# A change to a kernel

A Trainium2 kernel in raw Bass for eight cores. Each change is traced through the code before it is run; then its result is given, and at the end why.

## The inputs

From the reference program:

~~~python
D_MODEL = 1024
BATCH = 8
SEQ = 4096
DEPTH = 1
N_META = 16
BLOCK = 128
WINDOW = 128
HEAD_DIM = 64
A_HEADS = D_MODEL // 256
A_V_DIM = 2 * HEAD_DIM
A_WIDTH = A_HEADS * A_V_DIM
B_HEADS = D_MODEL // 128
B_KV_HEADS = max(1, B_HEADS // 4)
B_GROUP = B_HEADS // B_KV_HEADS
B_WIDTH = B_HEADS * HEAD_DIM
D_FF = -(-8 * D_MODEL // (3 * 256)) * 256
EPS = 1e-6
QA_W = A_HEADS * 2 * HEAD_DIM
KA_W = A_HEADS * 2 * HEAD_DIM
VA_W = A_WIDTH
QB_W = B_WIDTH
KB_W = B_KV_HEADS * HEAD_DIM
VB_W = B_KV_HEADS * HEAD_DIM
GATE_W = D_MODEL
PROJ_W = QA_W + KA_W + VA_W + QB_W + KB_W + VB_W + 2 * GATE_W
def setup_inputs(seed: int = 0) -> dict:
    key = jax.random.key(seed)
    ks = jax.random.split(key, 20)
    def w(k, shape, fan_in):
        return jax.random.normal(k, shape, jnp.float32) * (fan_in ** -0.5)
    def gain(k, shape):
        return 1.0 + 0.02 * jax.random.normal(k, shape, jnp.float32)
    return {
        "x": jax.random.normal(ks[0], (BATCH, SEQ, D_MODEL), jnp.float32),
        "meta_tokens": jax.random.normal(ks[1], (N_META, D_MODEL), jnp.float32),
        "norm_mix": gain(ks[2], (DEPTH, D_MODEL)),
        "w_in": w(ks[3], (DEPTH, D_MODEL, PROJ_W), D_MODEL),
        "lambda_q1": 0.1 * jax.random.normal(ks[4], (DEPTH, HEAD_DIM), jnp.float32),
        "lambda_k1": 0.1 * jax.random.normal(ks[5], (DEPTH, HEAD_DIM), jnp.float32),
        "lambda_q2": 0.1 * jax.random.normal(ks[6], (DEPTH, HEAD_DIM), jnp.float32),
        "lambda_k2": 0.1 * jax.random.normal(ks[7], (DEPTH, HEAD_DIM), jnp.float32),
        "subln_gain": gain(ks[8], (DEPTH, A_V_DIM)),
        "sink_logits": 0.5 * jax.random.normal(ks[9], (DEPTH, B_HEADS), jnp.float32),
        "w_branch_a": w(ks[10], (DEPTH, A_WIDTH, D_MODEL), A_WIDTH),
        "w_branch_b": w(ks[11], (DEPTH, B_WIDTH, D_MODEL), B_WIDTH),
        "w_out": w(ks[12], (DEPTH, D_MODEL, D_MODEL), D_MODEL),
        "norm_ffn": gain(ks[13], (DEPTH, D_MODEL)),
        "w_ff_gate": w(ks[14], (DEPTH, D_MODEL, D_FF), D_MODEL),
        "w_ff_up": w(ks[15], (DEPTH, D_MODEL, D_FF), D_MODEL),
        "w_ff_down": w(ks[16], (DEPTH, D_FF, D_MODEL), D_FF),
        "norm_final": gain(ks[17], (D_MODEL,)),
    }
~~~

## The kernel

This version passes the check below. Parts that the changes do not touch are left out, as marked.

~~~python
import numpy as np
import ml_dtypes
import concourse.bass as bass
import concourse.mybir as mybir
from concourse.bass_utils import run_bass_kernel_spmd
F32 = mybir.dt.float32
BF16 = mybir.dt.bfloat16
AF = mybir.ActivationFunctionType
ALU = mybir.AluOpType
AX = mybir.AxisListType
D = 1024
SEQ = 4096
NMETA = 16
L = SEQ + NMETA
DFF = 2816
PROJ_W = 4352
# ... lines 17 to 19 left out
SLOPE_B = [2.0 ** (-1.0 * (i + 1)) for i in range(8)]
NEG = -8.0 * 30000.0 * 16.0
# ... lines 22 to 28 stand in the diff
        self.nc = nc
        self.off = base
        self.limit = limit
        self.n = 0
    def alloc(self, name, shape, dt):
        nbytes = int(np.prod(shape[1:])) * (2 if dt == BF16 else 4)
        o = (self.off + 63) // 64 * 64
        assert o + nbytes <= self.limit, (name, o, nbytes, self.limit)
        self.off = o + nbytes
        self.n += 1
        return self.nc.alloc_sbuf_tensor_at(f"{name}_{self.n}", list(shape), dt, offset=o)
# ... lines 40 to 47 left out
        for qb in range(4):
# ... lines 49 to 63 left out
def first_order():
    jobs, order = [], []
    def job(kind, t, i, on):
        jobs.append(dict(j=len(jobs), kind=kind, t=t, i=i, on=on))
        order.append(("job", jobs[-1]))
    for kb in range(5):
        order.append(("turn", kb))
    for t in range(8):
# ... lines 72 to 75 left out
        job("KB", t, 0, "v")
        for i in range(4):
            job("V", t, i, "v")
# ... lines 79 to 90 stand in the diff
            job("KBm", t, 0, "a")
            job("Vm", t, 0, "v")
            job("VBm", t, 0, "v")
# ... lines 94 to 98 left out
def attention_items():
    tiles = []
    n = grp = nbias = 0
    for T in range(8):
        items = []
        for hi, h in enumerate(HEADS):
# ... lines 105 to 109 left out
            for gi, (gname, blocks) in enumerate(groups):
                for bi, blk in enumerate(blocks):
                    items.append(dict(br="A", n=n, T=T, h=h, kv=T * 4 + hi, gname=gname, blk=blk, first=(bi == 0),
                                      last=(bi == len(blocks) - 1), first_group=(gi == 0),
# ... lines 114 to 119 left out
        for i in range(4 * T, 4 * T + 4):
            kinds = [(-1, -1)] + ([(0, i - 1)] if i > 0 else []) + [(1, i)] + ([(2, i + 1)] if i < 31 else [])
            for ti, (ty, j) in enumerate(kinds):
                items.append(dict(br="B", n=n, T=T, i=i, ty=ty, blk=j, first=(ti == 0), last=(ti == len(kinds) - 1),
                                  grp=grp, rows=16 if ty < 0 else 128, bias=False, nb=nbias, head_start=False,
                                  tile_start=False))
# ... lines 126 to 130 left out
def kv_range(T, h):
    slope = SLOPE_A[h]
    blocks = ([j for j in range(0, 4 * T) if slope * (128.0 * (4 * T - j - 1) + 1.0) < THR] + list(range(4 * T, 4 * T + 4))
              + [j for j in range(4 * T + 4, 32) if slope * (128.0 * (j - 4 * T - 4) + 1.0) < THR])
# ... lines 135 to 149 stand in the diff
            for part in range(2):
                yield "W", T, blk, half, part
# ... lines 152 to 156 left out
        for sel in range(2):
            for part in range(2):
                yield "gu", T, f, sel, part
    for half in range(2):
        for blk in range(4):
            for k in range(6):
                yield "dn", T, half, blk, k
def ring_job(step):
# ... lines 165 to 170 stand in the diff
        return step[:4], step[4] == 0, step[4] == 1
    if k == "dn":
        return step[:4], step[4] == 0, step[4] == 5
# ... lines 174 to 176 left out
class Order:
    def __init__(self, tiles):
        self.tiles = tiles
        self.steps = []
        self.at = dict(pe=0.0, act=0.0, dve=0.0, pool=0.0)
        self.ready = {("q", 0): 20.0}
        self.bank = [0.0, 0.0]
        self.jobs = 0
        self.of = {}
        self.later = []
        self.done = set()
    def run(self, engine, need, cost):
        t = max([self.at[engine]] + [self.ready.get(n, 0.0) for n in need]) + cost
        self.at[engine] = t
        return t
    def claim(self, name):
        self.of[name] = self.jobs % 2
        self.jobs += 1
    def emit(self, st):
        self.steps.append(st)
        self.done.add(st if st[0] not in "sv" else (st[0], st[1]["n"]))
        k, rd = st[0], self.ready
# ... lines 199 to 220 left out
        elif k == "fin":
            T, h, kk = st[1:]
# ... lines 223 to 233 left out
        else:
            name, first, last = ring_job(st)
# ... lines 236 to 243 left out
            if k == "dn" and st[4] == 5:
                cost = 0.434
# ... lines 246 to 265 stand in the diff
                if half == 1:
                    self.later.append(("sq", T, blk))
# ... lines 268 to 272 left out
            elif k == "gu":
                T, f = st[1:3]
                self.bank[self.of["gu", T, f, 0]] = self.run("dve", [("tg", T, f)], 0.69) + 0.1
                self.bank[b] = rd["hid", T] = self.run("dve", ["job"], 0.69) + 0.1
            elif k == "dn":
                T, half, blk = st[1:4]
# ... lines 279 to 287 stand in the diff
            T, blk = st[1:]
            rd["sqa"] = self.run("act", [("W", T, blk)], 1.25) + 0.1
            rd["rs", T, blk] = self.run("pool", ["sqa"], 1.7) + 0.1
# ... lines 291 to 299 left out
        elif k == "fo":
            T, blk = st[1:]
            t = self.run("dve", [("fo", T, blk)], 1.3) + 0.1
            rd["lx", T + 1, blk] = t + 5.0
            if T < 7:
                self.later.append(("lx", T + 1, blk))
# ... lines 306 to 323 stand in the diff
            return [("hs", st[1], st[2])]
        if k == "gu" and st[2:] == (0, 0, 0):
            return [("mT", st[1])]
# ... lines 327 to 329 left out
    def may(self, st):
        k, done = st[0], self.done
        if k == "v":
            it = st[1]
            if it["br"] == "A" and it["last"] and it["first_group"]:
                return not any(x[0] == "fin" and x[3] < 2 for x in self.later)
            if it["br"] == "B" and it["last"] and it["i"] >= 2:
# ... lines 337 to 344 stand in the diff
            return hn == 0 or ("yt", (hn - 1) // 4, HEADS[(hn - 1) % 4]) in done
        elif k in ("yt", "bt"):
# ... lines 347 to 363 left out
    def when(self, st):
        k, rd = st[0], self.ready
        if k == "s":
            it = st[1]
            need = [("half", it["n"] - 1)] + ([("q", it["T"])] if it["tile_start"] else [])
# ... lines 369 to 377 left out
        elif k in ("rs", "fo", "lx"):
            need = [st]
        else:
            name, first, last = ring_job(st)
# ... lines 382 to 386 left out
    def build(self):
        att = []
        items = [it for tile in self.tiles for it in tile]
        for it in items:
# ... lines 391 to 396 left out
        for k, it in att:
# ... lines 398 to 400 left out
        for i, (k, it) in enumerate(att):
# ... lines 402 to 404 left out
        part = []
        for T in range(-1, 8):
# ... lines 407 to 459 left out
def ring_tables(steps):
    jobs = {}
    for st in steps:
        name, first, last = ring_job(st)
# ... lines 464 to 466 left out
    for st in steps:
        name, first, last = ring_job(st)
# ... lines 469 to 484 left out
def build_nc():
    nc = bass.Bass("TRN2", target_bir_lowering=False)
    def din(name, shape, dt=F32):
        return nc.dram_tensor(name, list(shape), dt, kind="ExternalInput").ap()
    x = din("x", [SEQ, D])
    meta = din("meta_tokens", [NMETA, D])
    w_in = din("w_in", [D, PROJ_W])
    w_ba = din("w_branch_a", [512, D])
    w_bb = din("w_branch_b", [512, D])
    w_out = din("w_out", [D, D])
    w_g = din("w_ff_gate", [D, DFF])
    w_u = din("w_ff_up", [D, DFF])
    w_d = din("w_ff_down", [DFF, D])
# ... lines 498 to 507 left out
    out = nc.dram_tensor("out", [SEQ, D], F32, kind="ExternalOutput").ap()
    w_scr = nc.dram_tensor("w_scr", [UNITS, 128, 2048], BF16, kind="Internal").ap()
    k_scr = nc.dram_tensor("k_scr", [4, 128, 4096], BF16, kind="Internal").ap()
# ... lines 511 to 517 stand in the diff
        return PS3[:, i, :]
    def bankb(i):
        return PSF.ap()[:, i * 512:(i + 1) * 512].bitcast(BF16)
    A = Arena(nc, SBUF_LO, SBUF_HI)
# ... lines 522 to 554 left out
    ybb = [A.alloc("ybb", [128, 512], BF16) for _ in range(2)]
    area_g = A.off + 2112
    A1 = Arena(nc, area_a, area_g)
# ... lines 558 to 595 stand in the diff
    accv = acc[:].rearrange("p (q s) c -> p q s c", s=2)
    def sem(name):
        return nc.alloc_semaphore(name)
    d_id, d_const, v_lam, a_lam, v_chain, p_ones = sem("d_id"), sem("d_const"), sem("v_lam"), sem("a_lam"), sem("v_chain"), sem("p_ones")
    d_xt = [sem(f"d_xt{i}") for i in range(4)]
    a_sq, p_rs, v_xs, t_tr, v_zh = sem("a_sq"), sem("p_rs"), sem("v_xs"), sem("t_tr"), sem("v_zh")
# ... lines 602 to 617 stand in the diff
    tiles = attention_items()
# ... lines 619 to 625 stand in the diff
    def oreg(s, qb):
        ri = qb * 2 + s
        return 3 + ri // 3, (ri % 3) * 129, ri
    def sbank(n, half):
        return (2 * n + half) % 3
    def rbank(name):
# ... lines 632 to 657 stand in the diff
            return [unit(st[1], "W", st[3], 0), unit(st[1], "W", st[3], 1)]
        if st[0] == "gu" and st[2] % 2 == 1 and st[4] == 1:
            return [unit(st[1], "gu", st[2], st[3])]
# ... lines 661 to 663 left out
    def program_tensor(pe):
        pe.wait_ge(d_id, 32)
        seen = set()
        for what, arg in order1:
            if what == "turn":
# ... lines 669 to 672 left out
                if kb >= 2:
                    pe.wait_ge(v_zh, kb - 1)
# ... lines 675 to 701 left out
            for c in range(8):
# ... lines 703 to 726 left out
                elif kind == "Q":
                    ins = pe.matmul(bank(b), lhsT=Wq[:, c, i * 128:(i + 1) * 128], rhs=Zt[t][:, c, :],
                                    start=(c == 0), stop=(c == 7))
                else:
# ... lines 731 to 737 stand in the diff
                on, count = ring_no[j - 2]["free"]
                if on == "a":
                    pe.wait_ge(a_free, count)
                else:
                    pe.wait_ge(v_free, count)
        def weights(u):
            pe.wait_ge(d_w[u % NW], 16 * (u // NW + 1))
            return Wr[u % NW]
        for st in steps:
# ... lines 747 to 755 left out
                if it["tile_start"]:
# ... lines 757 to 779 left out
            elif k == "v":
# ... lines 781 to 799 left out
                ins.then_inc(t_pv, 1)
            elif k == "yt":
# ... lines 802 to 807 left out
                ins.then_inc(t_job, 1)
            elif k == "bt":
                T, i = st[1:]
                claim(st)
                pe.wait_ge(v_g, [it["grp"] for it in tiles[T] if it["br"] == "B" and it["i"] == i][0] + 1)
                for cc in range(4):
# ... lines 814 to 827 stand in the diff
                T, f, br = st[1:]
                claim(st)
                w = weights(unit(T, "Y", f, br))
                if f == 0 and br == 0:
                    pe.wait_ge(v_free, max([freed(("yt", T, h)) for h in HEADS] +
# ... lines 833 to 836 left out
                ins.then_inc(t_job, 1)
            elif k == "W":
                T, blk, half, part = st[1:]
# ... lines 840 to 842 left out
                if blk == 0 and half == 0 and part == 0:
                    pe.wait_ge(p_m, 8 * (T + 1))
# ... lines 845 to 858 left out
            elif k == "gu":
                T, f, sel, part = st[1:]
# ... lines 861 to 871 left out
            elif k == "dn":
                T, half, blk, kk = st[1:]
# ... lines 874 to 876 left out
                nf = 4 if kk < 5 else 2
# ... lines 878 to 888 left out
    def program_scalar(act):
# ... lines 890 to 898 left out
        for what, arg in order1:
# ... lines 900 to 910 left out
                continue
# ... lines 912 to 923 stand in the diff
                               func=AF.Copy).then_inc(a_first, 1)
# ... lines 925 to 928 left out
        for st in steps:
            k = st[0]
            if k == "s":
                it = st[1]
                n, rows, T, blk = it["n"], it["rows"], it["T"], it["blk"]
                if n >= 2:
                    act.wait_ge(t_pv, n - 1)
                for half in range(2):
                    if it["bias"]:
                        act.wait_ge(v_b, 2 * it["nb"] + half + 1)
                    elif half == 0:
                        act.wait_ge(t_s, n + 1)
                    if it["br"] == "A" and it["gname"] != "diag":
                        h = it["h"]
                        col = h * 32 + (4 * T - blk) if it["gname"] == "below" else 128 + h * 32 + (blk - 4 * T - 4)
                        act.activation(out=Pt[n % 2][:, half, :], in_=PS3[:, sbank(n, half), :], func=AF.Exp, scale=0.125,
                                       bias=cst[:, col:col + 1]).then_inc(a_p, 1)
                    else:
# ... lines 947 to 959 stand in the diff
                act.wait_ge(v_free, freed(("W", T, blk, 1)))
# ... lines 961 to 967 left out
            elif k == "gu" and st[3] == 0 and st[4] == 1:
                T, f = st[1:3]
                act.wait_ge(t_job, ring[st[:4]]["j"] + 1)
                if T * 22 + f >= 2:
                    pT, pf = divmod(T * 22 + f - 2, 22)
                    act.wait_ge(v_free, freed(("gu", pT, pf, 1)))
                act.activation(out=tg[f % 2][:, :], in_=bank(rbank(st[:4])), func=AF.Tanh, scale=0.5).then_inc(a_tg, 1)
# ... lines 975 to 983 left out
    def program_vector(ve):
# ... lines 985 to 1046 left out
        for st in steps:
            k = st[0]
            if k == "s" and st[1]["bias"]:
                it = st[1]
                ve.wait_ge(t_s, it["n"] + 1)
                for s in range(2):
                    sb = PS3[:, sbank(it["n"], s), :]
                    off = 384 - 128 * (it["blk"] - 4 * it["T"])
# ... lines 1055 to 1101 left out
            elif k == "fin":
                T, h, kk = st[1:]
# ... lines 1104 to 1112 left out
                elif kk == 3:
                    ve.wait_ge(p_sq, hn + 1)
                    ve.tensor_reduce(out=ss4[:, 0, :], in_=t4[:, :, :], axis=AX.X, op=ALU.add).then_inc(v_ss, 1)
                elif kk == 4:
                    ve.wait_ge(p_ss, hn + 1)
                    if hn > 0:
                        ve.wait_ge(t_job, ring["yt", (hn - 1) // 4, HEADS[(hn - 1) % 4]]["j"] + 1)
                    for qb in range(4):
# ... lines 1121 to 1126 stand in the diff
                if T > 0:
                    ve.wait_ge(t_job, ring["Y", T - 1, 7, 1]["j"] + 1)
                ve.tensor_copy(out=yT[:, h, :], in_=bankb(rbank(st))[:, 0:512]).then_inc(v_free, 1)
            elif k == "bt":
                T, i = st[1:]
                ve.wait_ge(t_job, ring[st]["j"] + 1)
                ve.tensor_copy(out=yT[:, 4:8, (i % 4) * 128:(i % 4 + 1) * 128],
# ... lines 1134 to 1144 stand in the diff
                ve.wait_ge(t_job, ring[st[:4]]["j"] + 1)
                ve.wait_ge(d_x[blk], 16 * (T + 1))
                ve.scalar_tensor_tensor(out=h1[:, blk, half * 512:(half + 1) * 512], in0=bank(rbank(st[:4])), scalar=0.5,
                                        in1=h1[:, blk, half * 512:(half + 1) * 512], op0=ALU.mult, op1=ALU.add).then_inc(v_free, 1)
            elif k == "rs":
# ... lines 1150 to 1152 left out
                if m >= 2:
                    ve.wait_ge(t_job, ring["tr", (m - 2) // 4, (m - 2) % 4]["j"] + 1)
                ve.tensor_scalar(out=hsb[blk % 2][:, :], in0=h1[:, blk, :], scalar1=stt[:, blk, 2:3], scalar2=None,
                                 op0=ALU.mult).then_inc(v_hs, 1)
            elif k == "tr":
                T, blk = st[1:]
                pv = bankb(rbank(st)).rearrange("p (c t) -> p c t", t=128)
                ve.wait_ge(t_job, ring[st]["j"] + 1)
                ve.tensor_tensor(out=mT[:, :, blk * 128:(blk + 1) * 128], in0=pv[:, :, :],
                                 in1=gffn[:, :].unsqueeze(2).broadcast_to([128, 8, 128]), op=ALU.mult).then_inc(v_free, 1)
# ... lines 1163 to 1171 left out
            elif k == "dn" and st[4] == 5:
                T, half, blk = st[1:4]
# ... lines 1174 to 1181 left out
    def program_gpsimd(po):
# ... lines 1183 to 1192 left out
        po.dma_start(out=Wk[:], in_=w_in[:, 512:1024].rearrange("(c p) n -> p c n", p=128)).then_inc(d_wk, 16)
        def load_weights(k):
            if k == 0:
                po.dma_start(out=Wkvb[:], in_=w_in[:, 2048:2304].rearrange("(c p) n -> p c n", p=128)).then_inc(d_wkvb, 16)
            elif k == 1:
                po.dma_start(out=Wv[:], in_=w_in[:, 1024:1536].rearrange("(c p) n -> p c n", p=128)).then_inc(d_wv, 16)
            elif k == 2:
                po.dma_start(out=Wq[:], in_=w_in[:, 0:512].rearrange("(c p) n -> p c n", p=128)).then_inc(d_wq, 16)
            else:
                for g in range(2):
                    for r in range(4):
# ... lines 1204 to 1235 stand in the diff
            po.wait_ge(a_sq, kb + 1)
# ... lines 1237 to 1247 stand in the diff
            T, h = kv // 4, HEADS[kv % 4]
            b0, b1 = kv_range(T, h)
# ... lines 1250 to 1252 left out
        po.wait_ge(a_first, count1["a"])
        po.wait_ge(v_first, count1["v"])
# ... lines 1255 to 1281 stand in the diff
                if hn > 0:
                    po.wait_ge(v_y, hn)
# ... lines 1284 to 1288 left out
            elif k == "fin" and st[3] == 2:
# ... lines 1290 to 1292 left out
                po.tensor_tensor(out=yv4[:, :, :], in0=yv4[:, :, :], in1=t4[:, :, :], op=ALU.add).then_inc(p_chain, 1)
# ... lines 1294 to 1304 left out
            elif k == "fsq":
# ... lines 1306 to 1320 stand in the diff
                sp.wait_ge(v_xs, kb - 3)
            sp.dma_start(out=xt[kb % 4][:, :], in_=x[(kb - 1) * 128:kb * 128, :]).then_inc(d_xt[kb % 4], 16)
        sp.dma_start(out=xt[0][:16, :], in_=meta).then_inc(d_xt[0], 16)
        load_block(1)
        sp.dma_start(out=ident[:], in_=ident_d).then_inc(d_id, 16)
        load_block(2)
        sp.dma_start(out=gmix[:], in_=n_mix.rearrange("(c p) -> p c", p=128), allow_slow_non_contiguous=True).then_inc(d_id, 16)
# ... lines 1328 to 1337 left out
        for what, arg in order1:
# ... lines 1339 to 1346 left out
            if kind == "K" and i == 3:
# ... lines 1348 to 1353 stand in the diff
                sp.wait_ge(a_first, jb["done"])
                sp.dma_start(out=qa_scr[t], in_=qst[0][:]).then_inc(d_qst[0], 16)
            elif kind == "QB" and i == 3:
                sp.wait_ge(a_first, jb["done"])
                sp.dma_start(out=qb_scr[t], in_=qst[1][:]).then_inc(d_qst[1], 16)
        sp.wait_ge(t_first, NJ1)
        sp.wait_ge(a_first, count1["a"])
        sp.wait_ge(v_first, count1["v"])
# ... lines 1362 to 1420 stand in the diff
                load_x(T, blk)
            elif k == "fo":
                T, blk = st[1:]
# ... lines 1424 to 1433 stand in the diff
                        nu += 1
                        sp.wait_ge(t_u, nu)
                    else:
                        sp.wait_ge(t_job, ring[ring_job(st)[0]]["j"] + 1)
                    load_unit(u + NW)
        for blk in range(4):
            sp.wait_ge(d_out[blk], 16 * 8)
# ... lines 1441 to 1466 left out
~~~

## The check

Each version is built for the chip and then run in the instruction-level simulator with its race detector on. The run must end, and the outputs must be finite and agree with the reference within bounds. A version can fail by a data race, a semaphore race, a deadlock, NaN or inf, wrong values, a read of memory that it has not written, or a refusal by the build. The simulator fills memory that was never written with NaN and refuses most reads of bytes that still belong to an earlier tile. The race detector takes semaphore waits and drains, with what follows from them, as order. Queue order serves between TensorE's matmuls and transposes, except in the row-tile case below; on another engine it does not order a compute instruction's write after an earlier compute instruction's read, whatever the distance. It also counts as data races, when nothing orders them, two engines on one PSUM bank and 32-partition quadrant, reads included; two matmuls from different row tiles of one tiling mode into one bank and quadrant; and two Pool instructions in which different Q7 cores both read or both write the same 16 partitions, the cores being counted from each operand's start partition. A wait on an engine's compute instruction covers its earlier compute instructions. Most reads of SBUF or PSUM bytes last written under another tensor's name are refused, padding included.

## Change 1, to the kernel above

~~~diff
--- before.py
+++ after.py
@@ -22,7 +22,8 @@
 THR = 60.0
 HEADS = (3, 2, 1, 0)
 NW = 9
-UNITS = 42
+UNITS = 50
+NSG = 5
 SBUF_LO, SBUF_HI = 16512, 229344
 class Arena:
     def __init__(self, nc, base, limit):
@@ -79,12 +80,14 @@
             job("VB", t, i, "a")
             if i in (1, 3) and t < 7:
                 order.append(("turn", 6 + 4 * t + i // 2))
-        for h in range(4):
-            job("Q", t, h, "a")
+        if t == 0:
+            for h in range(4):
+                job("Q", t, h, "a")
         if t < 7:
             order.append(("turn", 8 + 4 * t))
-        for r in range(4):
-            job("QB", t, r, "a")
+        if t == 0:
+            for r in range(4):
+                job("QB", t, r, "a")
         if t == 0:
             for h in range(4):
                 job("Km", t, h, "a")
@@ -135,15 +138,21 @@
     return min(blocks), max(blocks) + 1
 def fill_steps(T):
     if T < 0:
-        for t in range(8):
-            for f in range(8):
-                for br in range(2):
-                    for part in range(2):
-                        yield "G", t, f, br, part
-        yield ("gates_done",)
+        for t in range(1, 8):
+            for i in range(8):
+                for part in range(2):
+                    yield "Q", t, i, part
         return
+    ahead = NSG - 1
+    for f in range(ahead):
+        for br in range(2):
+            for part in range(2):
+                yield "G", T, f, br, part
     for f in range(8):
         for br in range(2):
+            if f + ahead < 8:
+                for part in range(2):
+                    yield "G", T, f + ahead, br, part
             yield "Y", T, f, br
     for blk in range(4):
         for half in range(2):
@@ -165,6 +174,8 @@
     k = step[0]
     if k == "G":
         return step[:4], step[4] == 0, step[4] == 1
+    if k == "Q":
+        return step[:3], step[3] == 0, step[3] == 1
     if k == "W":
         return step[:4], step[4] == 0, step[4] == 1
     if k == "gu":
@@ -246,20 +257,20 @@
             rd["job"] = self.run("pe", ["bank"] + self.needs(st), cost) + 0.15
             if not last:
                 return
-            if k == "G":
-                if st[1:4] == (0, 7, 1):
-                    rd["q", 1] = rd["job"] + 25.0
-                self.bank[b] = self.run("act", ["job"], 0.6) + 0.1
+            if k == "Q":
+                self.bank[b] = self.run("dve", ["job"], 0.69) + 0.1
+                if st[2] == 7:
+                    rd["q", st[1]] = self.bank[b] + 15.0
+            elif k == "G":
+                self.bank[b] = rd["gt", st[1:4]] = self.run("act", ["job"], 0.6) + 0.1
             elif k in ("yt", "bt"):
                 self.bank[b] = self.run("dve", ["job"], 0.45) + 0.1
             elif k == "Y":
                 T, f, br = st[1:]
-                self.bank[b] = self.run("dve", ["job"], 0.69) + 0.1
+                self.bank[b] = self.run("dve", ["job", ("gt", st[1:])], 0.69) + 0.1
                 if br == 1:
                     rd["m"] = self.bank[b]
                     rd["m", T] = rd["m"] = self.run("pool", ["m"], 1.3) + 0.1
-                    if f == 0:
-                        rd["sg", T, 7] = rd["m"] + 8.0
             elif k == "W":
                 T, blk, half = st[1:4]
                 self.bank[b] = rd["W", T, blk] = self.run("dve", ["job"], 0.69) + 0.1
@@ -279,9 +290,6 @@
                 self.bank[b] = rd["dn", T, blk] = self.run("dve", ["job"], 0.69) + 0.1
                 if half == 1:
                     self.later.append(("fsq", T, blk))
-                    if blk == 3:
-                        for f in range(2, 7):
-                            rd["sg", T + 1, f] = rd["job"] + 3.0 + 3.0 * (f - 1)
     def other(self, st):
         k, rd = st[0], self.ready
         if k == "sq":
@@ -306,18 +314,12 @@
         elif k == "lx":
             T, blk = st[1:]
             rd["x", T, blk] = rd["lx", T, blk] + 6.0
-        elif k == "gates_done":
-            t = max(self.at.values())
-            for f in range(2, 7):
-                rd["sg", 0, f] = t + 4.0 + 3.0 * f
     def needs(self, st):
         k = st[0]
         if k == "yt":
             return [("yt", st[1], st[2])]
         if k == "bt":
             return [("bt", st[2])]
-        if k == "Y":
-            return [("sg", st[1], st[2])]
         if k == "W":
             return [("m", st[1]), ("x", st[1], st[2])]
         if k == "tr":
@@ -337,8 +339,8 @@
                 return ("bt", (it["i"] - 2) // 4, it["i"] - 2) in done
         elif k == "s":
             it = st[1]
-            if it["tile_start"] and it["T"] == 1:
-                return ("G", 0, 7, 1, 1) in done
+            if it["tile_start"] and it["T"] >= 1:
+                return ("Q", it["T"], 7, 1) in done
         elif k == "fin" and st[3] == 4:
             T, h = st[1:3]
             hn = T * 4 + HEADS.index(h)
@@ -511,7 +513,7 @@
     v_scr = nc.dram_tensor("v_scr", [4, 128, 32, 129], BF16, kind="Internal").ap()
     qa_scr = nc.dram_tensor("qa_scr", [8, 128, 4, 512], BF16, kind="Internal").ap()
     qb_scr = nc.dram_tensor("qb_scr", [8, 128, 4, 512], BF16, kind="Internal").ap()
-    g_scr = nc.dram_tensor("g_scr", [64, 128, 2, 512], F32, kind="Internal").ap()
+    z_scr = nc.dram_tensor("z_scr", [8, 128, 4096], BF16, kind="Internal").ap()
     PSF = nc.alloc_psum_tensor("psf", [128, 8 * 512], F32)
     PS3 = PSF.ap().rearrange("p (b n) -> p b n", n=512)
     def bank(i):
@@ -558,38 +560,41 @@
     A1.n = 100
     Wk = A1.alloc("Wk", [128, 8, 512], BF16)
     Wv = A1.alloc("Wv", [128, 8, 512], BF16)
-    Wq = A1.alloc("Wq", [128, 8, 512], BF16)
-    Wqb = A1.alloc("Wqb", [128, 8, 512], BF16)
     Wkvb = A1.alloc("Wkvb", [128, 8, 256], BF16)
     xt = [A1.alloc("xt", [128, D], F32) for _ in range(4)]
     xs = [A1.alloc("xs", [128, D], BF16) for _ in range(2)]
-    qst = [A1.alloc("qst", [128, 4, 512], BF16) for _ in range(2)]
     kst = A1.alloc("kst", [128, 4, 512], BF16)
     vst = A1.alloc("vst", [128, 4, 4, 129], BF16)
     lamt = A1.alloc("lamt", [128, 4, 64], F32)
     lamj = A1.alloc("lamj", [128, 2, 64], F32)
-    G = Arena(nc, area_g, SBUF_HI)
-    G.n = 200
-    Zt = [G.alloc("Zt", [128, 8, 512], BF16) for _ in range(8)]
-    Wg = G.alloc("Wg", [128, 8, 2048], BF16)
-    gst = [G.alloc("gst", [128, 512], F32) for _ in range(4)]
-    B = Arena(nc, area_g, SBUF_HI)
+    B = Arena(nc, area_g + 8192, SBUF_HI)
     B.n = 300
     QT1 = B.alloc("qt1", [128, 4, 512], BF16)
     QTb1 = B.alloc("qtb1", [128, 4, 512], BF16)
-    sgD = [B.alloc("sgG", [128, 2, 512], F32) for _ in range(2)]
-    Wr = [B.alloc("Wr", [128, 2048], BF16) for _ in range(4)]
+    Wr14 = [B.alloc("Wr", [128, 2048], BF16) for _ in range(4)]
     h1 = B.alloc("h1", [128, 4, D], F32)
     mT = B.alloc("mT", [128, 8, 512], BF16)
     hsb = [B.alloc("hsb", [128, D], BF16) for _ in range(2)]
     tg = [B.alloc("tg", [128, 512], F32) for _ in range(2)]
     hid_at = B.off
     hidT = B.alloc("hidT", [128, 22, 512], BF16)
-    Wr += [B.alloc("Wr", [128, 2048], BF16) for _ in range(NW - 4)]
+    Wr0 = B.alloc("Wr", [128, 2048], BF16)
+    qst_at = B.off
+    Wr58 = [B.alloc("Wr", [128, 2048], BF16) for _ in range(NW - 5)]
+    Wr = [Wr0] + Wr14 + Wr58
+    G = Arena(nc, area_g, qst_at)
+    G.n = 200
+    Zt = [G.alloc("Zt", [128, 8, 512], BF16) for _ in range(8)]
+    assert G.off <= hid_at
+    G.off = hid_at
+    Wq = G.alloc("Wq", [128, 8, 512], BF16)
+    Wqb = G.alloc("Wqb", [128, 8, 512], BF16)
+    Q = Arena(nc, qst_at, SBUF_HI)
+    Q.n = 500
+    qst = [Q.alloc("qst", [128, 4, 512], BF16) for _ in range(4)]
     H = Arena(nc, hid_at, B.off)
     H.n = 400
-    sgH = [H.alloc("sgG", [128, 2, 512], F32) for _ in range(5)]
-    sgG = sgD + sgH
+    sgG = [H.alloc("sgG", [128, 2, 512], F32) for _ in range(NSG)]
     QT = [QT0, QT1]
     QTb = [QTb0, QTb1]
     neglam = lams[:, 4:5]
@@ -602,16 +607,16 @@
     p_half, p_chain = sem("p_half"), sem("p_chain")
     v_rr, p_acc, p_sq = sem("v_rr"), sem("p_acc"), sem("p_sq")
     v_ss, p_ss, p_rs2, p_rsf = sem("v_ss"), sem("p_ss"), sem("p_rs2"), sem("p_rsf")
-    d_wk, d_wkvb, d_wv, d_wq, d_wqb, d_wg = sem("d_wk"), sem("d_wkvb"), sem("d_wv"), sem("d_wq"), sem("d_wqb"), sem("d_wg")
+    d_wk, d_wkvb, d_wv, d_wq, d_wqb = sem("d_wk"), sem("d_wkvb"), sem("d_wv"), sem("d_wq"), sem("d_wqb")
     t_first, a_first, v_first = sem("t_first"), sem("a_first"), sem("v_first")
-    d_kst, d_vst, d_qst, d_scr = sem("d_kst"), sem("d_vst"), [sem("d_qst0"), sem("d_qst1")], [sem(f"d_scr{i}") for i in range(4)]
+    d_kst, d_vst, d_zst, d_z = sem("d_kst"), sem("d_vst"), sem("d_zst"), sem("d_z")
+    d_qst, d_scr = [sem(f"d_qst{i}") for i in range(4)], [sem(f"d_scr{i}") for i in range((UNITS + 5) // 6)]
     d_tab, d_q, d_kv = sem("d_tab"), [sem("d_q0"), sem("d_q1")], [sem("d_kv0"), sem("d_kv1")]
     t_s, v_b, a_p, t_pv, v_g = sem("t_s"), sem("v_b"), sem("a_p"), sem("t_pv"), sem("v_g")
     v_y = sem("v_y")
     t_job, a_free, v_free = sem("t_job"), sem("a_free"), sem("v_free")
-    d_gst = [sem(f"d_gst{i}") for i in range(4)]
     d_w, t_u = [sem(f"d_w{i}") for i in range(NW)], sem("t_u")
-    d_sg, d_x, d_out = [sem(f"d_sg{i}") for i in range(7)], [sem(f"d_x{i}") for i in range(4)], [sem(f"d_out{i}") for i in range(4)]
+    d_x, d_out = [sem(f"d_x{i}") for i in range(4)], [sem(f"d_out{i}") for i in range(4)]
     p_m, a_sq2, v_hs, a_tg, a_sqf, v_o = sem("p_m"), sem("a_sq2"), sem("v_hs"), sem("a_tg"), sem("a_sqf"), sem("v_o")
     jobs1, order1, count1 = first_order()
     NJ1 = len(jobs1)
@@ -619,7 +624,6 @@
     steps = Order(tiles).build()
     ring, ring_no = ring_tables(steps)
     NCONST = 9
-    GLAST = ring["G", 7, 7, 1]["j"]
     first_b = min(it["grp"] for it in tiles[0] if it["br"] == "B")
     def block_rows(kb):
         return 16 if kb == 0 else 128
@@ -632,26 +636,41 @@
         return 6 + ring[name]["j"] % 2
     def freed(name):
         return ring[name]["free"][1]
-    def gate_slot(T, f):
-        if f in (0, 7):
-            return 0, 2 * T + (1 if f == 0 else 2)
-        return f, T + 1
     def unit(T, kind, *a):
+        if kind == "G":
+            pair, br = a
+            return T * UNITS + (0, 2, 4, 8)[pair] + br * (1, 1, 2, 1)[pair]
         if kind == "Y":
             f, br = a
-            return T * UNITS + (f // 4) * 2 + br
+            return T * UNITS + (5 + 2 * br if f < 4 else 10 + br)
         if kind == "W":
             half, part = a
-            return T * UNITS + 4 + half * 2 + part
+            return T * UNITS + 12 + half * 2 + part
         if kind == "gu":
             f, sel = a
-            return T * UNITS + 8 + f // 2 * 2 + sel
+            return T * UNITS + 16 + f // 2 * 2 + sel
         half, k = a
-        return T * UNITS + 30 + half * 6 + k
-    def scr_group(u):
-        return 0 if u < 8 else 1 if u < 18 else 2 if u < 30 else 3
-    SCR_ALL = (8, 10, 12, 12)
+        return T * UNITS + 38 + half * 6 + k
+    source = {}
+    for i in range(8):
+        source[unit(0, "G", i // 2, i % 2)] = ("G", i // 2, i % 2)
+        if i < 4:
+            source[unit(0, "Y", i // 2 * 4, i % 2)] = ("Y", i // 2, i % 2)
+            source[unit(0, "W", i // 2, i % 2)] = ("W", i // 2, i % 2)
+    for i in range(22):
+        source[unit(0, "gu", i // 2 * 2, i % 2)] = ("gu", i // 2, i % 2)
+    for i in range(12):
+        source[unit(0, "dn", i // 6, i % 6)] = ("dn", i // 6, i % 6)
+    assert len(source) == UNITS
+    def load_q_at(T):
+        at = [i for i, st in enumerate(steps) if st == ("Q", T, 7, 1)]
+        if T >= 2:
+            at += [i for i, st in enumerate(steps) if st[0] == "v" and st[1]["T"] == T - 2 and st[1]["br"] == "B"]
+        return max(at)
+    q_at = {load_q_at(T): T for T in range(1, 8)}
     def units_done(st):
+        if st[0] == "G" and st[2] % 2 == 1 and st[4] == 1:
+            return [unit(st[1], "G", st[2] // 2, st[3])]
         if st[0] == "Y" and st[2] in (3, 7):
             return [unit(st[1], "Y", st[2], st[3])]
         if st[0] == "W" and st[2] == 3 and st[4] == 1:
@@ -731,7 +750,6 @@
                     ins = pe.matmul(bank(b), lhsT=Wqb[:, c, i * 128:(i + 1) * 128], rhs=Zt[t][:, c, :],
                                     start=(c == 0), stop=(c == 7))
             ins.then_inc(t_first, 1)
-        pe.wait_ge(d_wg, 64)
         def claim(name):
             j = ring[name]["j"]
             if j >= 2:
@@ -814,14 +832,28 @@
                     ins = pe.transpose(out=bankb(rbank(st))[:, cc * 128:(cc + 1) * 128],
                                        in_=ybb[i % 2][:, cc * 128:(cc + 1) * 128], identity=ident[:, :])
                 ins.then_inc(t_job, 1)
+            elif k == "Q":
+                t, i, part = st[1:]
+                name = st[:3]
+                if part == 0:
+                    claim(name)
+                wq = Wq if i < 4 else Wqb
+                for c in range(4 * part, 4 * part + 4):
+                    ins = pe.matmul(bank(rbank(name)), lhsT=wq[:, c, i % 4 * 128:(i % 4 + 1) * 128], rhs=Zt[t][:, c, :],
+                                    start=(c == 0), stop=(c == 7))
+                if part == 1:
+                    ins.then_inc(t_job, 1)
             elif k == "G":
-                t, f, br, part = st[1:]
+                T, f, br, part = st[1:]
                 name = st[:4]
                 if part == 0:
                     claim(name)
+                if f == 0 and br == 0 and part == 0 and T > 0:
+                    pe.wait_ge(d_z, 16 * T)
+                w = weights(unit(T, "G", f // 2, br))
                 for c in range(4 * part, 4 * part + 4):
-                    ins = pe.matmul(bank(rbank(name)), lhsT=Wg[:, c, br * 1024 + f * 128:br * 1024 + (f + 1) * 128],
-                                    rhs=Zt[t][:, c, :], start=(c == 0), stop=(c == 7))
+                    ins = pe.matmul(bank(rbank(name)), lhsT=w[:, c * 256 + f % 2 * 128:c * 256 + (f % 2 + 1) * 128],
+                                    rhs=Zt[0][:, c, :], start=(c == 0), stop=(c == 7))
                 if part == 1:
                     ins.then_inc(t_job, 1)
             elif k == "Y":
@@ -912,12 +944,8 @@
             kind, t, i, b = jb["kind"], jb["t"], jb["i"], jb["j"] % 6
             act.wait_ge(t_first, jb["j"] + 1)
             if kind == "Q":
-                if i == 0 and t > 0:
-                    act.wait_ge(d_qst[0], 16 * t)
                 act.activation(out=qst[0][:, i, :], in_=bank(b), func=AF.Copy).then_inc(a_first, 1)
             elif kind == "QB":
-                if i == 0 and t > 0:
-                    act.wait_ge(d_qst[1], 16 * t)
                 act.activation(out=qst[1][:, i, :], in_=bank(b), func=AF.Copy).then_inc(a_first, 1)
             elif kind == "VB":
                 act.activation(out=Vb[:, 1 + 4 * t + i, :, 0:64], in_=bank(b)[:, 0:128].rearrange("p (g d) -> p g d", d=64),
@@ -947,13 +975,11 @@
                         act.activation(out=Pt[n % 2][:rows, half, :], in_=PS3[:rows, sbank(n, half), :], func=AF.Exp,
                                        scale=0.125).then_inc(a_p, 1)
             elif k == "G" and st[4] == 1:
-                t, f, br, part = st[1:]
-                q = t * 8 + f
+                T, f, br, part = st[1:]
                 act.wait_ge(t_job, ring[st[:4]]["j"] + 1)
-                g = 2 * q + br
-                if g >= 4:
-                    act.wait_ge(d_gst[g % 4], 16 * (g // 4))
-                act.activation(out=gst[g % 4][:, :], in_=bank(rbank(st[:4])), func=AF.Tanh, scale=0.5).then_inc(a_free, 1)
+                if f >= NSG:
+                    act.wait_ge(p_m, 8 * T + f - NSG + 1)
+                act.activation(out=sgG[f % NSG][:, br, :], in_=bank(rbank(st[:4])), func=AF.Tanh, scale=0.5).then_inc(a_free, 1)
             elif k == "sq":
                 T, blk = st[1:]
                 m = T * 4 + blk
@@ -1121,6 +1147,13 @@
                         ins = ve.scalar_tensor_tensor(out=ybf4[:, qb, :], in0=yv4[:, qb, :], scalar=ss4[:, 1, qb:qb + 1],
                                                       in1=subln[:, :], op0=ALU.mult, op1=ALU.mult)
                     ins.then_inc(v_y, 1)
+            elif k == "Q" and st[3] == 1:
+                t, i, part = st[1:]
+                qb = (2 * t + i // 4) % 4
+                ve.wait_ge(t_job, ring[st[:3]]["j"] + 1)
+                if i % 4 == 0 and t >= 2:
+                    ve.wait_ge(d_qst[qb], 16 * (t // 2))
+                ve.tensor_copy(out=qst[qb][:, i % 4, :], in_=bank(rbank(st[:3]))).then_inc(v_free, 1)
             elif k == "yt":
                 T, h = st[1:]
                 ve.wait_ge(t_job, ring[st]["j"] + 1)
@@ -1134,11 +1167,10 @@
                                in_=bankb(rbank(st))[:, 0:512].rearrange("p (c t) -> p c t", t=128)).then_inc(v_free, 1)
             elif k == "Y":
                 T, f, br = st[1:]
-                slot, use = gate_slot(T, f)
+                sg = sgG[f % NSG]
                 ve.wait_ge(t_job, ring[st]["j"] + 1)
-                if br == 0:
-                    ve.wait_ge(d_sg[slot], 16 * use)
-                ve.scalar_tensor_tensor(out=sgG[slot][:, br, :], in0=sgG[slot][:, br, :], scalar=1.0, in1=bank(rbank(st)),
+                ve.wait_ge(a_free, freed(("G", T, f, br)))
+                ve.scalar_tensor_tensor(out=sg[:, br, :], in0=sg[:, br, :], scalar=1.0, in1=bank(rbank(st)),
                                         op0=ALU.add, op1=ALU.mult).then_inc(v_free, 1)
             elif k == "W" and st[4] == 1:
                 T, blk, half = st[1:4]
@@ -1204,32 +1236,26 @@
                         po.dma_start(out=Wqb[:, :, r * 128 + g * 64:r * 128 + (g + 1) * 64],
                                      in_=w_in[:, 1536 + (g * 4 + r) * 64:1536 + (g * 4 + r + 1) * 64].rearrange("(c p) d -> p c d", p=128)
                                      ).then_inc(d_wqb, 16)
-        def load_wg(j):
-            po.dma_start(out=Wg[:, :, j * 512:(j + 1) * 512],
-                         in_=w_in[:, 2304 + j * 512:2304 + (j + 1) * 512].rearrange("(c p) n -> p c n", p=128)).then_inc(d_wg, 16)
         def cast_unit(u):
-            if u < 4:
-                wsrc = (w_ba, w_bb)[u % 2]
-                po.dma_start(out=w_scr[u].rearrange("p (c n) -> p c n", n=512),
-                             in_=wsrc[:, (u // 2) * 512:(u // 2 + 1) * 512].rearrange("(c p) n -> p c n", p=128)
-                             ).then_inc(d_scr[scr_group(u)], 16)
-            elif u < 8:
-                half, part = (u - 4) // 2, u % 2
-                po.dma_start(out=w_scr[u].rearrange("p (c n) -> p c n", n=512),
-                             in_=w_out[part * 512:(part + 1) * 512, half * 512:(half + 1) * 512].rearrange("(c p) n -> p c n", p=128)
-                             ).then_inc(d_scr[scr_group(u)], 16)
-            elif u < 30:
-                pair, sel = (u - 8) // 2, u % 2
-                wsrc = (w_g, w_u)[sel]
-                po.dma_start(out=w_scr[u].rearrange("p (c n) -> p c n", n=256),
-                             in_=wsrc[:, pair * 256:(pair + 1) * 256].rearrange("(c p) n -> p c n", p=128)
-                             ).then_inc(d_scr[scr_group(u)], 16)
+            kind, a, b = source[u]
+            if kind == "G":
+                at = 2304 + b * 1024 + a * 256
+                to = w_scr[u].rearrange("p (c n) -> p c n", n=256)
+                of = w_in[:, at:at + 256].rearrange("(c p) n -> p c n", p=128)
+            elif kind == "Y":
+                to = w_scr[u].rearrange("p (c n) -> p c n", n=512)
+                of = (w_ba, w_bb)[b][:, a * 512:(a + 1) * 512].rearrange("(c p) n -> p c n", p=128)
+            elif kind == "W":
+                to = w_scr[u].rearrange("p (c n) -> p c n", n=512)
+                of = w_out[b * 512:(b + 1) * 512, a * 512:(a + 1) * 512].rearrange("(c p) n -> p c n", p=128)
+            elif kind == "gu":
+                to = w_scr[u].rearrange("p (c n) -> p c n", n=256)
+                of = (w_g, w_u)[b][:, a * 256:(a + 1) * 256].rearrange("(c p) n -> p c n", p=128)
             else:
-                half, kk = (u - 30) // 6, (u - 30) % 6
-                nf = 4 if kk < 5 else 2
-                po.dma_start(out=w_scr[u, :, 0:nf * 512].rearrange("p (c n) -> p c n", n=512),
-                             in_=w_d[kk * 512:kk * 512 + nf * 128, half * 512:(half + 1) * 512].rearrange("(c p) n -> p c n", p=128)
-                             ).then_inc(d_scr[scr_group(u)], 16)
+                nf = 4 if b < 5 else 2
+                to = w_scr[u, :, 0:nf * 512].rearrange("p (c n) -> p c n", n=512)
+                of = w_d[b * 512:b * 512 + nf * 128, a * 512:(a + 1) * 512].rearrange("(c p) n -> p c n", p=128)
+            po.dma_start(out=to, in_=of).then_inc(d_scr[u // 6], 16)
         po.wait_ge(p_half, 1)
         for kb in range(33):
             rows = block_rows(kb)
@@ -1237,11 +1263,11 @@
             root(stt[:rows, 4 + kb % 4, 0:1], stt[:rows, kb % 4, 0:1], EPS).then_inc(p_rs, 1)
             if 2 <= kb < 6:
                 load_weights(kb - 2)
-            elif 8 <= kb < 12:
-                load_wg(kb - 8)
-            elif kb >= 12 and kb % 2 == 0:
-                cast_unit((kb - 12) // 2)
+            elif kb >= 10 and kb % 2 == 0:
+                cast_unit((kb - 10) // 2)
         def load_q(T):
+            for i in range(2 * T, 2 * T + 2):
+                po.wait_ge(d_qst[i % 4], 16 * (T // 2 + 1))
             po.dma_start(out=QT[T % 2][:], in_=qa_scr[T]).then_inc(d_q[T % 2], 16)
             po.dma_start(out=QTb[T % 2][:], in_=qb_scr[T]).then_inc(d_q[T % 2], 16)
         def load_kv(kv):
@@ -1255,27 +1281,27 @@
         po.wait_ge(v_zh, 33)
         po.wait_ge(d_kst, 128)
         po.wait_ge(d_vst, 128)
-        po.wait_ge(d_qst[0], 128)
-        po.wait_ge(d_qst[1], 128)
         load_q(0)
         load_kv(0)
         load_kv(1)
-        for st in steps:
+        for si, st in enumerate(steps):
             k = st[0]
+            if si in q_at:
+                T = q_at[si]
+                po.wait_ge(t_job, ring["Q", T, 7]["j"] + 1)
+                if T >= 2:
+                    po.wait_ge(t_pv, tiles[T - 2][-1]["n"] + 1)
+                load_q(T)
             if k == "v":
                 it = st[1]
                 if it["br"] == "A" and it["last"] and it["last_group"] and it["kv"] + 2 < 32:
                     po.wait_ge(t_pv, it["n"] + 1)
                     load_kv(it["kv"] + 2)
-                if it["br"] == "B" and it["last"] and it["i"] % 4 == 3 and 2 <= it["T"] + 2 < 8:
-                    po.wait_ge(t_pv, it["n"] + 1)
-                    load_q(it["T"] + 2)
-            elif k == "G" and st[3:] == (1, 1):
-                if st[1:3] == (0, 7):
-                    po.wait_ge(t_job, ring[st[:4]]["j"] + 1)
-                    load_q(1)
-                if st[2] % 2 == 1 and st[1] > 0 and 7 + st[1] * 4 + st[2] // 2 < 30:
-                    cast_unit(7 + st[1] * 4 + st[2] // 2)
+            elif k == "Q" and st[3] == 1 and st[2] % 2 == 1 and st[1] * 4 + st[2] // 2 < 28:
+                cast_unit(12 + (st[1] - 1) * 4 + st[2] // 2)
+            elif k == "gu" and st[1] == 0 and st[3:] == (0, 1) and st[2] < 14:
+                po.wait_ge(t_job, ring[st[:4]]["j"] + 1)
+                cast_unit(36 + st[2])
             elif k == "fin" and st[3] == 1:
                 hn = st[1] * 4 + HEADS.index(st[2])
                 po.wait_ge(v_rr, hn + 1)
@@ -1306,15 +1332,11 @@
                 T, blk = st[1:]
                 po.wait_ge(a_sqf, T * 4 + blk + 1)
                 root(stt[:, 4 + blk, 2:3], stt[:, 4 + blk, 0:1], EPS).then_inc(p_rsf, 1)
-            elif k == "W" and st[1] == 0 and st[3:] == (1, 1):
-                cast_unit(38 + st[2])
             elif k == "Y" and st[3] == 1:
                 T, f = st[1:3]
-                if T == 0:
-                    cast_unit(30 + f)
-                slot, use = gate_slot(T, f)
+                sg = sgG[f % NSG]
                 po.wait_ge(v_free, freed(st))
-                po.tensor_tensor(out=mT[:, f, :], in0=sgG[slot][:, 0, :], in1=sgG[slot][:, 1, :], op=ALU.add).then_inc(p_m, 1)
+                po.tensor_tensor(out=mT[:, f, :], in0=sg[:, 0, :], in1=sg[:, 1, :], op=ALU.add).then_inc(p_m, 1)
     def program_sync(sp):
         def load_block(kb):
             if kb >= 4:
@@ -1348,6 +1370,9 @@
                 sp.wait_ge(v_first, jb["done"])
                 sp.dma_start(out=k_scr[:, :, 512 * t:512 * (t + 1)].rearrange("h p n -> p h n"), in_=kst[:]).then_inc(d_kst, 16)
             elif kind == "V" and i == 3:
+                if t > 0:
+                    sp.wait_ge(v_zh, 5 + 4 * t)
+                    sp.dma_start(out=z_scr[t].rearrange("p (c n) -> p c n", n=512), in_=Zt[t][:]).then_inc(d_zst, 16)
                 sp.wait_ge(v_first, jb["done"])
                 sp.dma_start(out=v_scr[:, :, 4 * t:4 * t + 4, :].rearrange("h p k n -> p h k n"), in_=vst[:]).then_inc(d_vst, 16)
             elif kind == "Q" and i == 3:
@@ -1362,59 +1387,44 @@
         sp.wait_ge(v_zh, 33)
         sp.wait_ge(d_kst, 128)
         sp.wait_ge(d_vst, 128)
-        sp.wait_ge(d_qst[0], 128)
-        sp.wait_ge(d_qst[1], 128)
+        sp.wait_ge(d_qst[0], 16)
+        sp.wait_ge(d_qst[1], 16)
         sp.dma_start(out=wtab[:], in_=wt_d).then_inc(d_tab, 16)
         sp.dma_start(out=bwt[:].rearrange("p t g n -> p (t g n)"), in_=bwt_d).then_inc(d_tab, 16)
         def load_unit(u):
             w = u % UNITS
-            n = 1024 if w in (35, 41) else 2048
+            n = 1024 if w in (43, 49) else 2048
             if u < UNITS:
-                sp.wait_ge(d_scr[scr_group(u)], 16 * SCR_ALL[scr_group(u)])
+                sp.wait_ge(d_scr[u // 6], 16 * min(6, UNITS - u // 6 * 6))
             sp.dma_start(out=Wr[u % NW][:, 0:n], in_=w_scr[w][:, 0:n]).then_inc(d_w[u % NW], 16)
-        def load_gates(T, f):
-            slot = gate_slot(T, f)[0]
-            sp.dma_start(out=sgG[slot][:], in_=g_scr[T * 8 + f]).then_inc(d_sg[slot], 16)
         def load_x(T, blk):
             m = T * 4 + blk
             sp.dma_start(out=h1[:, blk, :], in_=x[128 * m:128 * (m + 1), :]).then_inc(d_x[blk], 16)
         nu = 0
+        load_unit(0)
         for st in steps:
             k = st[0]
-            if k == "G" and st[4] == 1:
-                t, f, br = st[1:4]
-                g = (t * 8 + f) * 2 + br
-                sp.wait_ge(a_free, freed(st[:4]))
-                sp.dma_start(out=g_scr[g // 2, :, br, :], in_=gst[g % 4][:]).then_inc(d_gst[g % 4], 16)
-                if (f, br) == (7, 1) and t >= 1:
-                    sp.wait_ge(t_job, ring[st[:4]]["j"] + 1)
-                    if t == 1:
-                        for i in range(4):
-                            sp.wait_ge(d_gst[i], 16)
-                        load_gates(0, 0)
-                        load_gates(0, 1)
-                    elif t < 4:
-                        load_unit(2 * t - 4)
-                        load_unit(2 * t - 3)
-                    elif t == 5:
-                        for blk in range(4):
-                            load_x(0, blk)
-            elif k == "gates_done":
-                for i in range(4):
-                    sp.wait_ge(d_gst[i], 16 * 32)
-                for f in range(2, 7):
-                    load_gates(0, f)
-                for u in range(4, NW):
-                    load_unit(u)
-            elif k == "Y" and st[2:] == (1, 1):
+            if k == "Q" and st[2] % 4 == 3 and st[3] == 1:
+                t, i = st[1:3]
+                sp.wait_ge(v_free, freed(st[:3]))
+                sp.dma_start(out=(qa_scr, qb_scr)[i // 4][t], in_=qst[(2 * t + i // 4) % 4][:]).then_inc(d_qst[(2 * t + i // 4) % 4], 16)
+                if st == ("Q", 2, 7, 1):
+                    for u in range(1, 5):
+                        load_unit(u)
+                elif st == ("Q", 4, 7, 1):
+                    for blk in range(4):
+                        load_x(0, blk)
+                elif st == ("Q", 7, 7, 1):
+                    for i in range(4):
+                        sp.wait_ge(d_qst[i], 16 * 4)
+                    for u in range(5, NW):
+                        load_unit(u)
+            elif k == "G" and st[2:] == (7, 1, 1) and st[1] < 7:
                 T = st[1]
-                sp.wait_ge(p_m, 8 * T + 1)
-                load_gates(T, 7)
-            elif k == "W" and st[2:] == (0, 1, 1) and st[1] < 7:
-                T = st[1]
-                sp.wait_ge(p_m, 8 * T + 8)
-                load_gates(T + 1, 0)
-                load_gates(T + 1, 1)
+                if T == 0:
+                    sp.wait_ge(d_zst, 16 * 7)
+                sp.wait_ge(t_job, ring[st[:4]]["j"] + 1)
+                sp.dma_start(out=Zt[0][:], in_=z_scr[T + 1].rearrange("p (c n) -> p c n", n=512)).then_inc(d_z, 16)
             elif k == "lx":
                 T, blk = st[1:]
                 sp.wait_ge(d_out[blk], 16 * T)
@@ -1424,10 +1434,6 @@
                 m = T * 4 + blk
                 sp.wait_ge(v_o, m + 1)
                 sp.dma_start(out=out[128 * m:128 * (m + 1), :], in_=h1[:, blk, :]).then_inc(d_out[blk], 16)
-            if k == "dn" and st[2:] == (1, 3, 5) and st[1] < 7:
-                sp.wait_ge(t_job, ring[st[:4]]["j"] + 1)
-                for f in range(2, 7):
-                    load_gates(st[1] + 1, f)
             for u in units_done(st):
                 if u + NW < 8 * UNITS:
                     if st[0] == "dn" and st[4] < 5:
~~~

### Trace

1. Hunks in diff order.
 - Constants: UNITS 42 to 50, NSG = 5.
 - `first_order`: Q and QB jobs only for t = 0.
 - `fill_steps`: Q jobs for t = 1..7 during attention tile 0; G moved into each tile, four f ahead of Y.
 - `ring_job`, `Order`: Q as a ring job with key `step[:3]`; a tile start with T >= 1 needs `("Q", T, 7, 1)`.
 - DRAM: g_scr removed, z_scr added.
 - Arenas: B starts at area_g + 8192; Wq and Wqb overlay hidT; four qst overlay Wr58; five sgG overlay hidT.
 - Semaphores: d_wg, d_gst and d_sg removed; d_zst and d_z added; d_qst now four; d_scr regrouped by six.
 - Units: `unit` renumbered; `source` and `load_q_at` added; `units_done` given a G branch.
 - TensorE: Q step; G reads Wr and Zt[0].
 - ScalarE: tanh straight into sgG. VectorE: Q copy into qst; Y waits a_free. Pool: casts, `load_q`. SP: Zt stores, q stores, unit and x loads, Zt[0] reload.

2. Layout in bytes after area_g, all sizes multiples of 64.
 - One Zt is 8*512*2 = 8192, so Zt[t] spans 8192t to 8192(t+1), ending at 65536.
 - B from 8192: QT1 and QTb1 reach 16384; Wr14 16384 to 32768; h1 to 49152; mT to 57344; hsb to 61440; tg to 65536 = hid_at.
 - The assertion `G.off <= hid_at` holds with equality.
 - hidT is 22528, Wr0 4096, Wr58 16384, so the end is 108544. The old B was 8192 + 8192 + 16384 + 16384 + 8192 + 4096 + 4096 + 22528 + 20480 = 108544. The top is unchanged, so space closes.
 - Aliases that follow: QT1/QTb1 on Zt[1]; Wr[1], Wr[2] on Zt[2]; Wr[3], Wr[4] on Zt[3]; h1 blocks 0, 1 on Zt[4] and blocks 2, 3 on Zt[5]; mT on Zt[6]; hsb and tg on Zt[7].
 - Zt[0] has no alias in B.

3. Does the unit numbering follow use order? In one tile, G pairs 0 and 1 take 0..3. Then G f4 br0 is 4, Y f0 br0 is 5, G f4 br1 is 6, Y f0 br1 is 7. Pair 3 takes 8, 9; Y of f >= 4 takes 10, 11; W 12..15; gu 16..37; dn 38..49. That is 50 distinct values, matching `assert len(source) == UNITS`. The short dn units (k = 5) are 43 and 49, as `w in (43, 49)` has it. Casts: kb 10..32 even gives 0..11; Q gives 12 upward, and `< 28` admits t = 1..6 in full, 24 units, 12..35; gu gives 36..49. This closes.

4. sgG over Wq and Wqb: can tanh overwrite weights still in use? G follows every Q in the fill, ScalarE waits `t_job` of the G job, and MATMULs complete in program order by the Trainium skill's TensorE page. That wait covers every Q read. Reuse at f >= 5 waits `p_m` at 8T + f - 4, the sum of f - 5. This closes. VectorE reads sgG only after `a_free` of the same gate.

5. qst over Wr58: t = 1 uses slots 2, 3; t = 2 uses 0, 1. The copy for t >= 2 waits `d_qst[qb]` at 16*(t//2): t = 2 needs 16, the t = 0 store; t = 7 needs 48, three stores in slots 2 and 3 from t = 1, 3, 5. Before units 5..8, SP waits 64 on all four. Slot 0 has t = 0, 2, 4, 6, four stores. This closes. `load_q(T)` waits 16*(T//2 + 1), reached by the store for T itself.

6. z_scr: the store for t waits `v_zh` at 5 + 4t, all blocks of Zt[t]. The reload waits `d_zst` at 112, seven stores, and `t_job` of the last G, so its DRAM read and the Zt[0] overwrite are ordered. TensorE waits `d_z` at 16T.
 Who waits for the z_scr store's read of Zt[t] before Zt[t]'s bytes are reused? `load_q(1)` writes QT1 over Zt[1] after t_job and d_qst only. The printed d_zst wait is at G(0,7,1,1), much later. The later `d_vst` wait concerns another DMA. The Trainium skill says a later descriptor's completion on the same ring implies the earlier one has finished reading, so the chip may be safe; the check takes semaphores as order, and whether it credits this is not settled. It remains a possible race.

7. Weight loads on SP. The lines are:
 `if st == ("Q", 2, 7, 1):` then `for u in range(1, 5): load_unit(u)`.
 The only wait of this step is `sp.wait_ge(v_free, freed(st[:3]))`, the VectorE copy of job Q(2,7). Inside `load_unit` the wait is `d_scr[0]` at 96, for casts 0..5, issued by Pool in the first phase; it says nothing about Q(3).
 Destinations: u = 1, 2 go to Wr[1], Wr[2], on Zt[2], already used. u = 3, 4 go to Wr[3], Wr[4], bytes 24576 to 32768, exactly Zt[3].
 Who still reads Zt[3]? The fill is `for t in range(1, 8)`, so Q(3) comes after Q(2), and each Q(3,i,part) runs `rhs=Zt[t][:, c, :]` with t = 3. Its 64 matmuls are still to come, or starting, when SP passes the wait.

8. Can something order those reads before the DMA? v_free at Q(2,7)'s value is reached after PE job Q(2,7), which precedes Q(3,0). There is no wait on `t_job` for Q(3), nor does SP wait for any later Q before issuing units 3 and 4. Conversely, TensorE's Q branch waits only through `claim`, which asks for the bank freed two jobs earlier; it never waits d_w[3] or d_w[4]. Neither direction is ordered. Part of the `Order` code is left out, but the fill as printed gives t in ascending order and SP iterates the same `steps` list.

9. What happens in time? Q(3,0) uses the other ring bank, so TensorE may read Zt[3] while VectorE is still copying Q(2,7). The four DMAs, each with a fixed cost of about 2 µs, then write Wr[3] and Wr[4] across the remaining Q(3) jobs, which are spread over attention items. Early Q(3) reads and these writes are unordered accesses to one set of bytes: a data race. Later Q(3) reads would also find bytes written under Wr's name, which would be refused, but the unordered write meets an earlier read sooner.

10. The same test on h1: `elif st == ("Q", 4, 7, 1)` calls `load_x(0, blk)` for four blocks. Blocks 2 and 3 occupy 40960 to 49152, which is Zt[5], still to be read by Q(5). SP has waited only for Q(4,7). This is a second fault of the same form.

11. Forecast. Space, units, sgG and qst close. The certain fault is the load of units 3 and 4 over Zt[3] one t too early, followed by h1 over Zt[5]. The unwaited z_scr reads are a possible earlier race of the same class. Q(3,0) can start before SP's wait passes. A data race is expected.

Verdict before the run: it fails with a data race (chance of passing: 4 in 100).

### Result

The version failed with a data race.

~~~text
RaceCondition: Single-core race (core 0)
WRITE(Wr_305_97) without proper synchronization with prior op READ(Zt_204_114) which is PE instruction #1387, but this WRITE is only synchronized with PE instructions through #1386. The current op is SDMA packets on HWDGE queue of SP (qSPDynamicHW) engines 0,1,2,3,4,5,6,7,8,9,10,11,12,13,14,15 (#78 on engine 0).
Prior Instruction I-1737 :  PE Matmult out=[dt.float32@psf_set+3072:[[4096, 128], [1, 512]]] in=[dt.bfloat16@Zt_204_114_set:[[4096, 128], [1, 512]], dt.bfloat16@Wq_209_119_set:[[4096, 128], [1, 128]]] start_tensor_calc=True stop_tensor_calc=False tile_size=(128, 128) tile_position=(0, 0) 
Current Instruction I-32446 :  SP DMACopy out=[dt.bfloat16@Wr_305_97_set:[[2048, 128], [1, 2048]]] in=[dt.bfloat16@w_scr_set+786432:[[2048, 128], [1, 2048]]] queue=qSPDynamicHW mode=Copy oob_is_err=True cce_op=AluOpType.bypass single_packet=False ant_dge_precooked=True  update:S[d_w3]+=16
~~~

## Trying a fix

Step 7 found it: the write to `Wr_305_97` is unit 3 into `Wr[3]`, and `Zt_204_114` is `Zt[3]`, read by PE #1387 beyond the covered #1386. Loads must wait for Q(3,7); step 10's `load_x` needs Q(5,7). Moving both triggers supplies this.

~~~diff
--- before.py
+++ after.py
@@ -1409,8 +1409,8 @@
                 sp.wait_ge(v_free, freed(st[:3]))
                 sp.dma_start(out=(qa_scr, qb_scr)[i // 4][t], in_=qst[(2 * t + i // 4) % 4][:]).then_inc(d_qst[(2 * t + i // 4) % 4], 16)
-                if st == ("Q", 2, 7, 1):
+                if st == ("Q", 3, 7, 1):
                     for u in range(1, 5):
                         load_unit(u)
-                elif st == ("Q", 4, 7, 1):
+                elif st == ("Q", 5, 7, 1):
                     for blk in range(4):
                         load_x(0, blk)
~~~

The `v_free` wait at Q(3,7) follows every matmul on `Zt[2]` and `Zt[3]`; at Q(5,7) it covers `Zt[4]` and `Zt[5]`. Counts and space stay the same, and both triggers still precede tile 0's first gate, so no deadlock is added. The z_scr reads precede later V stores on the same rings, whose `d_vst` total is waited for. The remaining risk is a fault hidden further on, in the new gate path or in left-out lines. Chance of passing: 79 in 100.

The patched version passed the check.

The run confirms that no race is left in the check; the patched version was not run on a chip. The patch cures both overlaps and keeps the change. It also holds units 1 and 2 and h1 blocks 0 and 1 back by one `t`, although `Zt[2]` and `Zt[4]` were free already, so some overlap is given up. The h1 line is not proven by itself, since no run tested it alone.

## Why change 1 failed

The deciding rule, from the message, is that a write must be synchronized with the earlier read; a wait on the copy of one query job says nothing of the next job's matmuls.

Before the change the gate branch gave that order. SP waited `t_job` of the last gate of `t`, then loaded units `2 * t - 4` and `2 * t - 3`, so `Wr[2]` and `Wr[3]` were filled after the last gate of t = 3, and h1 after that of t = 5.

A chip is exposed too: the Q(3) matmuls may read weight bytes as activations and give wrong queries (not run).

The trace in hindsight. The forecast was right. Steps 7 and 8 decided it. Step 9 is false in one detail: it has the four DMAs write `Wr[3]` and `Wr[4]`, but only the loads of units 3 and 4 do; units 1 and 2 go to `Wr[1]` and `Wr[2]`, as step 7 says.

Step 9's words "Q(3,0) uses the other ring bank" and its timing rest on left-out schedule lines; the race does not need them. Step 10's second fault is mended in the patched version, which loads h1 after Q(5,7).

Step 6's doubt about the z_scr stores is answered by ring order. Each is followed on SP's queue by the V store of the same `t`, and within one ring a later packet's write comes after an earlier packet's read. With both spread over the same engines, the `d_vst` total of 128, for which Pool and SP wait, covers the reads of `Zt[t]`. So step 6 is false where it has `load_q(1)` follow `t_job` and `d_qst` only: Pool has waited for `d_vst` at 128 before it.

To carry over. When a buffer loaded by DMA is laid over operands consumed in a series, list the byte range of each overlaid operand. Check that the load is ordered after the last read of every one whose bytes it touches.
